# Two-layer mixer trunk with a dense and a mixture-of-experts feed-forward

A Trainium2 kernel in Tile, and a series of changes to it. Each change is traced through the code, then its result is given.

Weights stream through four static `raw` buffers; each half is split by the scalar engine into `hi` and by the vector engine into `lo`, in rings of seven, and `passes` multiplies the pairs into PSUM banks. In `moe` the last expert runs first as `e_last`; the other seven are sorted by token count, and `choose` enters one of five `ranked` orders or, for overfull experts, the loop in `general`. `run` works item by item: `up` of the current step, `finish` of the step before, then `turned`, while `down` pops queued gather and `add` pieces from `bits`. Token-sized tiles share six `t8` slots, `xset` holds two sets of gathered blocks, and results are summed into `acc`, which is normalised into `out`. Accesses to each tile are tracked in code order, and that tracking orders the engines and the DMAs.

## The inputs

The reference program's inputs, by name, type and shape:

~~~text
x: float32 [1, 256, 1024]
c: float32 [1, 1024]
w_ada: float32 [2, 1024, 6144]
b_ada: float32 [2, 6144]
w_in: float32 [2, 1024, 9224]
b_gates: float32 [2, 8]
conv_qk: float32 [2, 4, 2048]
hn_gain: float32 [2, 1024]
conv_short: float32 [2, 3, 1024]
w_out: float32 [2, 1024, 1024]
ln_g: float32 [2, 2, 1024]
ln_b: float32 [2, 2, 1024]
dense_w13: float32 [1, 1024, 7168]
dense_w2: float32 [1, 3584, 1024]
w_router: float32 [1, 1024, 8]
moe_w13: float32 [1, 8, 1024, 7168]
moe_w2: float32 [1, 8, 3584, 1024]
~~~

## The kernel

This version passes the check below. Parts that the changes do not touch are left out, as marked.

~~~python
from collections import deque
from contextlib import ExitStack
import concourse.bass as bass
import concourse.tile as tile
from concourse import mybir
from concourse._compat import with_exitstack
from concourse.masks import make_identity
F32 = mybir.dt.float32
F32R = mybir.dt.float32r
BF = mybir.dt.bfloat16
I32 = mybir.dt.int32
AF = mybir.ActivationFunctionType
OP = mybir.AluOpType
AX = mybir.AxisListType
IN_ORDER = {mybir.EngineType.DVE, mybir.EngineType.Activation}
D = 1024
S = 256
H = 4
DH = 256
FF = 3584
NE = 8
KC = D // 128
STEPS = FF // 512
ALPHA = 4.0 ** 0.25
EPS = 1e-5
OFF = 1000.0
NRAW = 4
NHI = 7
AHEAD = 4
BETW = 3
NR = NE - 1
C_QK, C_V, C_O, C_IG, C_FG = 0, 2048, 3072, 4096, 4100
C_CB, C_CC, C_CX, C_GA, C_GB = 4104, 5128, 6152, 7176, 8200
SH_A, SC_A, G_A, SH_F, SC_F, G_F = range(6)
@with_exitstack
def trunk(ctx: ExitStack, tc: tile.TileContext, x, c, w_ada, b_ada, w_in, b_gates, conv_qk,
          hn_gain, conv_short, w_out, ln_g, ln_b, dense_w13, dense_w2, w_router, moe_w13,
          moe_w2, out):
    nc = tc.nc
    V, A, T, G = nc.vector, nc.scalar, nc.tensor, nc.gpsimd
    const = ctx.enter_context(tc.tile_pool(name="const", bufs=1))
    wts = ctx.enter_context(tc.tile_pool(name="wts", bufs=1))
    big = ctx.enter_context(tc.tile_pool(name="big", bufs=6))
    half = ctx.enter_context(tc.tile_pool(name="half", bufs=5))
    rows = ctx.enter_context(tc.tile_pool(name="rows", bufs=1))
    small = ctx.enter_context(tc.tile_pool(name="small", bufs=2))
    before_moe = ctx.enter_context(ExitStack())
    dense = before_moe.enter_context(tc.tile_pool(name="dense", bufs=1))
    psum = ctx.enter_context(tc.tile_pool(name="psum", bufs=8, space=bass.MemoryType.PSUM))
    def bank(shape=(128, 512), name="bank"):
        return psum.tile(list(shape), F32, tag="bank", name=name)
    def t8(name, dt=F32):
        return big.tile([128, KC, S], dt, tag="t8", name=name)
    def tok8(name, dt=F32):
        return big.tile([128, 2, D], dt, tag="t8", name=name)
    def h4(name, dt=F32, shape=(128, 4, S)):
        return half.tile(list(shape), dt, tag="h4", name=name)
    def bcast(src, n):
        return bass.AP(tensor=src.tensor, offset=src.offset, ap=[[0, 128], [1, n]])
    def split(hi, lo, src):
        A.copy(hi, src)
        V.tensor_tensor(lo, src, hi.bitcast(F32), op=OP.subtract)
    turns = {}
    def turn(name, n, dt, size):
        if name not in turns:
            turns[name] = [0, [wts.tile([128, size], dt, name=f"{name}{i}") for i in range(n)]]
        t = turns[name]
        t[0] += 1
        return t[1][t[0] % n]
    def load(src):
        raw = turn("raw", NRAW, F32, 2048).rearrange("p (a b) -> p a b", a=src.shape[1])
        nc.sync.dma_start(raw, src)
        return raw
    def convert(raw, later=False):
        a = raw.shape[1]
        hi = turn("hi", NHI, F32R, 1024).rearrange("p (a b) -> p a b", a=a)
        lo = turn("lo", NHI, F32R, 1024).rearrange("p (a b) -> p a b", a=a)
        A.copy(hi, raw)
        if not later:
            V.tensor_tensor(lo, raw, hi.bitcast(F32), op=OP.subtract)
        return (hi, lo, raw) if later else (hi, lo)
    def halves(raw):
        n = raw.shape[1] // 2
        return [raw[:, i * n:i * n + n] for i in range(2)]
    plan, loaded, made = deque(), deque(), deque()
    def next_half():
        load_ahead(1)
        return convert(loaded.popleft(), True)
    def low(hi, lo, raw):
        V.tensor_tensor(lo, raw, hi.bitcast(F32), op=OP.subtract)
        return hi, lo
    def load_ahead(n):
        while len(loaded) < n and plan:
            loaded.extend(halves(load(plan.popleft())))
    def convert_ahead(n):
        while len(made) < n and (loaded or plan):
            load_ahead(1)
            made.append(convert(loaded.popleft()))
    def state():
        return [list(q) for q in (plan, loaded, made)], {k: t[0] for k, t in turns.items()}
    def restore(st):
        for q, old in zip((plan, loaded, made), st[0]):
            q.clear()
            q.extend(old)
        for k, n in st[1].items():
            turns[k][0] = n
    lead = [0]
    def unit():
        for _ in range(2):
            convert_ahead(1)
            yield made.popleft()
            convert_ahead(lead[0])
    def two_units():
        return [hl for _ in range(2) for hl in unit()]
    def cols(w, c0):
        return [w[:, kh * 4:kh * 4 + 4, c0:c0 + 512] for kh in range(2)]
    def rows_of(w, k0, n=2):
        return [w[:, k0 + 2 * u:k0 + 2 * u + 2, :] for u in range(n)]
    def kview(w):
        return w.rearrange("(c p) n -> p c n", p=128)
    ident = const.tile([128, 128], F32, name="ident")
    make_identity(nc, ident)
    both = const.tile([128, 64], F32, name="both")
    V.tensor_tensor(both, ident[:, 0:64], ident[:, 64:128], op=OP.add)
    ones = const.tile([128, 128], F32, name="ones")
    V.memset(ones, 1.0)
    neghalf = const.tile([128, 1], F32, name="neghalf")
    V.memset(neghalf, -0.5)
    cT = const.tile([128, 8], F32, name="cT")
    nc.scalar.dma_start(cT, c[0].rearrange("(p j) -> p j", j=8))
    cond = const.tile([128, 8], F32, name="cond")
# ... lines 132 to 134 left out
    def rows_to_cols(t, n, srcs):
        r = small.tile([128, 512], F32, tag="hf", bufs=2, name="prow")[0:n, 0:128]
        for d, src in srcs:
            nc.scalar.dma_start(r[d], src)
        pt = bank()
        T.transpose(pt[:, 0:n], r, ident[0:n, 0:n])
        A.copy(t, pt[:, 0:n])
    badaT = const.tile([128, 96], F32, name="badaT")
    rows_to_cols(badaT, 96, [(slice(0, 96), b_ada.rearrange("l (s p) -> (l s) p", p=128))])
    prm = [const.tile([128, 128], F32, name=f"prm{l}") for l in range(2)]
    bg = const.tile([64, 2], F32, name="bg")
# ... lines 146 to 157 left out
    def lng_col(l, i):
        b = 96 + l * 16 + i * 8
        return prm[0][:, b:b + 8], prm[1][:, b:b + 8]
    wr = const.tile([128, KC, NE], F32, name="wr")
    wada = [w_ada[l].rearrange("(p j) n -> p j n", j=8) for l in range(2)]
    in_order = [False]
    def behind(ins):
        if in_order[0]:
            tc.keep_in_program_order(ins)
    def ada_acc(l, s, hf, accs=None):
        c0 = s * D + hf * 512
        acc = accs or [dense.tile([128, 512], F32, tag=f"acc{i}", bufs=2 - i, name=f"acc{i}") for i in range(2)]
# ... lines 170 to 180 left out
        return accs
    def ada_col(l, s, dst, plus, hf, accs=None):
        acc = ada_acc(l, s, hf, accs)
        def then():
# ... lines 185 to 197 left out
        def then():
            pt = bank()
            T.matmul(pt, ones, acc, start=True, stop=True)
            V.scalar_tensor_tensor(d, pt, 1.0, d, op0=OP.add, op1=OP.add)
        return then
    tasks, second = [], []
    def background(more=True):
        while second:
            second.pop(0)()
        if more and tasks:
            second.append(tasks.pop(0)())
    def background_all():
        while tasks or second:
            background()
    def col_tasks(l, s, plus):
        dst = small.tile([128, 8], F32, tag="adac", bufs=4, name="adac")
        tasks.extend([lambda hf=hf: ada_col(l, s, dst, plus, hf) for hf in range(2)])
        return dst
    def row_tasks(l, s):
        dst = (rows if s == G_F else dense).tile([128, D], F32, tag="g1", name="g1")
        tasks.extend([lambda hf=hf: ada_row(l, s, dst, hf) for hf in range(2)])
        return dst
    def rsqrt_eps(dst, var):
        t = small.tile([128, 1], F32, tag="ve", bufs=4, name="ve")
        V.tensor_scalar(t, var, EPS, None, op0=OP.add)
        G.tensor_tensor(dst, t, neghalf, op=OP.pow)
    def stats(st, r, hf):
        V.bn_stats(st[:, hf, :], r[:, hf])
    def mean_rstd(st):
        mv = small.tile([128, 2], F32, tag="mv", name="mv")
        V.bn_aggr(mv, st)
        rstd = small.tile([128, 1], F32, tag="rstd", name="rstd")
        rsqrt_eps(rstd, mv[:, 1:2])
        return mv, rstd
    class Norm:
        def __init__(self, tb, y, xA, g1):
            self.tb, self.y, self.xA, self.g1 = tb, y, xA, g1
            self.r = h4("r", F32, (128, 2, 512))
            self.st = small.tile([128, 2, 6], F32, tag="st", name="st")
        def half(self, hf):
            s, r = slice(hf * 512, hf * 512 + 512), self.r
            V.tensor_tensor(r[:, hf], self.y[hf], self.g1[:, s], op=OP.mult)
            V.tensor_tensor(r[:, hf], r[:, hf], self.xA[:, self.tb, s], op=OP.add)
            stats(self.st, r, hf)
        def rstd(self):
            self.mv = mean_rstd(self.st)
        def out(self, z):
            mv, rstd = self.mv
            V.tensor_scalar(z[:, self.tb, :], self.r.rearrange("p a b -> p (a b)"), mv[:, 0:1], rstd,
                            op0=OP.subtract, op1=OP.mult)
    def ln_rows(l, i, scale=None):
        g = h4("lng", F32, (128, D))
        b = h4("lnb", F32, (128, D))
        nc.scalar.dma_start(g, bcast(ln_g[l, i], D))
        nc.scalar.dma_start(b, bcast(ln_b[l, i], D))
        if scale is not None:
            A.mul(g, g, scale)
            A.mul(b, b, scale)
        return g, b
    def residual(z, g, b):
        xA = tok8("xA")
        for tb in range(2):
            tc.keep_in_program_order(G.tensor_tensor(xA[:, tb], z[:, tb], g, op=OP.mult))
            G.tensor_tensor(xA[:, tb], xA[:, tb], b, op=OP.add)
        return xA
    def fold(l, i, sc1, sh):
        g, b = lng_col(l, i)
        Gc = small.tile([128, 8], F32, tag="Gc", name="Gc")
        Bc = small.tile([128, 8], F32, tag="Bc", name="Bc")
        V.tensor_tensor(Gc, g, sc1, op=OP.mult)
        V.tensor_tensor(Bc, b, sc1, op=OP.mult)
        V.tensor_tensor(Bc, Bc, sh, op=OP.add)
        return Gc, Bc
    def affine_tile(n, m):
        return small.tile([128, 512], F32, tag="hf", bufs=2, name="hf").rearrange("p (a b) -> p a b", a=n)[:, :, 0:m]
    def affine(dst, src, g, b, on_act):
        if on_act:
            A.activation(dst, src, AF.Identity, bias=b, scale=g)
        else:
            V.tensor_scalar(dst, src, g, b, op0=OP.mult, op1=OP.add)
    def z_turned(tb, z, q):
        pt = bank((128, 4, 128))
        for cc in range(4):
            ch = q * 4 + cc
            T.transpose(pt[:, cc], z[:, tb, ch * 128:ch * 128 + 128], ident)
        return pt
    def h_parts(tb, q, pt, Gc, Bc, hi, lo, on_act):
        t = affine_tile(4, 128)
        for cc in range(4):
            ch = q * 4 + cc
            affine(t[:, cc], pt[:, cc], Gc[:, ch:ch + 1], Bc[:, ch:ch + 1], on_act)
        cs, s = slice(q * 4, q * 4 + 4), slice(tb * 128, tb * 128 + 128)
        split(hi[:, cs, s], lo[:, cs, s], t)
    def make_h(tb, z, Gc, Bc, hi, lo):
        pts = [z_turned(tb, z, q) for q in range(2)]
        for q in range(2):
            h_parts(tb, q, pts[q], Gc, Bc, hi, lo, q == 0)
# ... lines 295 to 320 left out
    def group_banks():
        return [bank((128, 2, S), name="grp") for _ in range(2)]
# ... lines 323 to 333 left out
    def group(hi, lo):
        out_ = group_banks()
        for kh in range(2):
            group_half(out_, hi, lo, kh)
        return out_
    def passes(o, ahi, alo, whi, wlo, start, stop):
        T.matmul(o, ahi, whi, start=start, stop=False)
        T.matmul(o, alo, whi, start=False, stop=False)
        T.matmul(o, ahi, wlo, start=False, stop=stop)
# ... lines 343 to 351 left out
    def gates(mix, l, win, hi, lo):
# ... lines 353 to 356 left out
        grow = mix.tile([36, S], F32, name="grow")
        G.memset(grow, 0.0)
        gr = mix.tile([128, KC, 8], F32, name="graw")
# ... lines 360 to 368 left out
        f, e, bb, r = (mix.tile([4, S], F32, name=n) for n in ("gf", "ge", "gb", "gr"))
        M = f
# ... lines 371 to 382 left out
        gcol = mix.tile([128, 2, 36], F32, name="gcol")
        def then():
            pc = bank((128, 2, 36))
            for tb in range(2):
                T.transpose(pc[:, tb], grow[:, tb * 128:tb * 128 + 128], ident[0:36, 0:36])
            V.tensor_copy(gcol, pc)
# ... lines 389 to 401 left out
    def head_scores(mix, h, q, k, M, gcol):
        pM = bank()
        T.matmul(pM[:, 0:S], ident[0:H, h:h + 1].to_broadcast([H, 128]), M, start=True, stop=True)
        W = mix.tile([128, 384], F32, tag="W", bufs=2, name="W")
# ... lines 406 to 416 left out
        P = mix.tile([128, 384], F32, tag="P", bufs=2, name="P")
        V.scalar_tensor_tensor(P, ps[:, 0:384], DH ** -0.5, W, op0=OP.mult, op1=OP.mult)
        return P
    def head_num(mix, v_ext, h, P, gcol):
        hms = []
        for tb in range(2):
# ... lines 423 to 429 left out
            d = mix.tile([128, 2], F32, tag="den", bufs=2, name="den")
# ... lines 431 to 434 left out
            hm = mix.tile([128, DH], F32, tag="hm", bufs=4, name="hm")
            A.activation(hm, pn[:, 0:DH], AF.Copy, scale=d[:, 0:1])
            st = mix.tile([128, 6], F32, tag="hst", bufs=2, name="hst")
            V.bn_stats(st, hm)
            mv = mix.tile([128, 2], F32, tag="hmv", bufs=2, name="hmv")
            V.bn_aggr(mv, st)
            rstd = mix.tile([128, 1], F32, tag="hrs", bufs=2, name="hrs")
# ... lines 442 to 445 left out
    def head_out(h, hms, hmT):
        pt = bank((128, 2, S))
        for tb in range(2):
            for c in range(2):
                T.transpose(pt[:, c, tb * 128:tb * 128 + 128], hms[tb][:, c * 128:c * 128 + 128], ident)
        A.copy(hmT[:, 2 * h:2 * h + 2, :], pt)
    @with_exitstack
    def mixer(ctx, l, z, norms, Gc, Bc, xA, g1):
        mix = ctx.enter_context(tc.tile_pool(name=f"mix{l}", bufs=1))
        cpads = [mix.tile([128, 2, S + 3], F32, name=f"cpad{i}") for i in range(2)]
        upads = [mix.tile([128, 2, S + 2], F32, name=f"upad{i}") for i in range(1)]
# ... lines 457 to 460 left out
        v_ext = mix.tile([128, 2, H, DH + 1], F32, name="v_ext")
# ... lines 462 to 464 left out
        def v_passes(pv, tb, k, whi, wlo):
            ts = slice(tb * 128, tb * 128 + 128)
            passes(pv, hi[:, k, ts], lo[:, k, ts], whi[:, k % 2], wlo[:, k % 2], k == 0, k == KC - 1)
        def v_out(pv, cg, tb):
            A.copy(v_ext[:, tb, 2 * cg:2 * cg + 2, 0:DH], pv)
# ... lines 470 to 589 left out
        return [Norm(tb, y[tb], xA, g1) for tb in range(2)], gb
    def ffn(norms, gb, Gc, Bc, l, g1):
        z = tok8("z")
        hi, lo = t8("h_hi", F32R), t8("h_lo", F32R)
        y = []
        def down(j, ghi, glo):
            if j == 0:
                y.extend([bank() for _ in range(2)] for _ in range(2))
            if j < STEPS - 1:
                for u in range(2):
                    for i, hl in enumerate(unit()):
                        proj_units(y, [hl], 2 * u + i, ghi, glo, j == 0 and u == 0 and i == 0, False)
            else:
                parts = two_units()
                convert_ahead(2)
                proj_units(y, parts, 0, ghi, glo, False, True)
# ... lines 606 to 652 left out
        down(*prev)
        gb = ln_rows(l, 1, ALPHA)
        return [Norm(tb, y[tb], xA, g1) for tb in range(2)], gb
    @with_exitstack
    def moe(ctx, norms, gb, Gc, Bc, l, g1):
        order_ = ExitStack()
        order_.enter_context(tc.manual_schedule(engines=IN_ORDER | {mybir.EngineType.Pool}))
        z, hf = tok8("z"), t8("hf")
        def h_out(tb, q, pt, on_act):
            for cc in range(4):
                ch = q * 4 + cc
                affine(hf[:, ch, tb * 128:tb * 128 + 128], pt[:, cc], Gc[:, ch:ch + 1], Bc[:, ch:ch + 1], on_act)
        n0, n1 = norms
        for i in range(2):
            n0.half(i)
        n0.rstd()
        n0.out(z)
        for i in range(2):
            n1.half(i)
        n1.rstd()
        pts = [z_turned(0, z, q) for q in range(2)]
        for q in range(2):
            h_out(0, q, pts[q], True)
        ws = [next_half() for _ in range(2)]
        n1.out(z)
        before_moe.close()
        const = ctx.enter_context(tc.tile_pool(name="mconst", bufs=1))
        small = ctx.enter_context(tc.tile_pool(name="msmall", bufs=2))
        xgs = ctx.enter_context(tc.tile_pool(name="xgs", bufs=1))
        iota8 = const.tile([128, 2, NE], F32, name="iota8")
        G.iota(iota8, pattern=[[0, 2], [1, NE]], base=0, channel_multiplier=0, allow_small_or_imprecise_dtypes=True)
        slots = [const.tile([128, 128], F32, name=f"slots{i}") for i in range(3)]
        for i in range(2):
            G.iota(slots[i], pattern=[[1, 128]], base=128 * i - int(OFF), channel_multiplier=0,
                   allow_small_or_imprecise_dtypes=True)
        G.iota(slots[2].rearrange("p (a b) -> p a b", a=2), pattern=[[0, 2], [1, 64]], base=-int(OFF),
               channel_multiplier=0, allow_small_or_imprecise_dtypes=True)
        before = const.tile([128, 128], BF, name="before")
        V.memset(before, 1.0)
        G.affine_select(before, before, pattern=[[1, 128]], compare_op=OP.is_gt, fill=0.0, base=0,
                        channel_multiplier=-1)
        ones_b = const.tile([128, 128], BF, name="ones_b")
        V.memset(ones_b, 1.0)
        lgT = small.tile([NE, S], F32, tag="lgT", bufs=1, name="lgT")
        def logits(tb):
            pl, ts = bank(), slice(tb * 128, tb * 128 + 128)
            for k in range(KC):
                T.matmul(pl[0:NE, 0:128], wr[:, k], hf[:, k, ts], start=k == 0, stop=k == KC - 1)
            return pl
        pls = [logits(0)]
# ... lines 703 to 713 left out
        def r8(name, n=NE, dt=F32):
            return const.tile([128, 2, n], dt, name=name)
# ... lines 716 to 737 left out
        def col(t, e):
            return t[:, :, e:e + 1]
        ints = const.tile([128, NE], I32, name="ints")
        cnt = const.tile([128, NE], F32, name="cnt")
        V.tensor_copy(cnt, pp[:, 2])
        def order():
            key = const.tile([128, NR], F32, name="key")
            V.scalar_tensor_tensor(key, cnt[:, 0:NR], float(NE), iota8[:, 0, 0:NR], op0=OP.mult, op1=OP.subtract)
            above = const.tile([128, NR, NR], F32, name="above")
            V.tensor_tensor(above, key[:, None, :].to_broadcast([128, NR, NR]),
                            key[:, :, None].to_broadcast([128, NR, NR]), op=OP.is_gt)
            rank = const.tile([128, NR], F32, name="rank")
            V.tensor_reduce(rank, above, axis=AX.X, op=OP.add)
            sel_r = const.tile([128, NR, NR], F32, name="sel_r")
            V.tensor_tensor(sel_r, rank[:, None, :].to_broadcast([128, NR, NR]),
                            iota8[:, 0, 0:NR][:, :, None].to_broadcast([128, NR, NR]), op=OP.is_equal)
            def ranked(src, dst):
                t = small.tile([128, NR, NR], F32, tag="rk", name="rk")
                V.tensor_tensor(t, sel_r, src[:, None, 0:NR].to_broadcast([128, NR, NR]), op=OP.mult)
                V.tensor_reduce(dst, t, axis=AX.X, op=OP.add)
            eid = const.tile([128, NR], F32, name="eid")
            ranked(iota8[:, 0], eid)
            V.tensor_copy(ints[:, 0:NR], eid)
            cs = const.tile([128, NR], F32, name="cs")
            ranked(cnt, cs)
            over = const.tile([128, 3], F32, name="over")
            V.tensor_scalar(over[:, 0:1], cnt[:, NR:NE], 128.0, None, op0=OP.is_gt)
            V.tensor_scalar(over[:, 1:2], cs[:, 0:1], 192.0, None, op0=OP.is_gt)
            V.tensor_scalar(over[:, 2:3], cs[:, 1:2], 128.0, None, op0=OP.is_gt)
            most = const.tile([128, 1], F32, name="most")
            V.tensor_reduce(most, over, axis=AX.X, op=OP.max)
            heavy = const.tile([128, 1], F32, name="heavy")
            V.tensor_scalar(heavy, cs[:, 0:1], 128.0, None, op0=OP.is_gt)
            light = const.tile([128, 1], F32, name="light")
            V.tensor_scalar(light, heavy, -1.0, 1.0, op0=OP.mult, op1=OP.add)
            few = const.tile([128, 2], F32, name="few")
            for i, n in enumerate((5, 3)):
                V.tensor_scalar(few[:, i:i + 1], cs[:, NR - n:NR - n + 1], 64.0, None, op0=OP.is_gt)
            V.scalar_tensor_tensor(few[:, 0:1], few[:, 0:1], heavy, few[:, 1:2], op0=OP.mult, op1=OP.add)
            V.scalar_tensor_tensor(few[:, 0:1], light, 3.0, few[:, 0:1], op0=OP.mult, op1=OP.add)
            V.scalar_tensor_tensor(most, most, 5.0, few[:, 0:1], op0=OP.mult, op1=OP.add)
            V.tensor_copy(ints[:, NR:NE], most)
            for tb in range(2):
                ranked(pos[:, tb], pos_r[:, tb])
                ranked(gate[:, tb], gate_r[:, tb])
            for dst, src, o0, o6 in ((pos_x, pos_r, -128.0, -64.0), (gate_x, gate_r, 0.0, 0.0)):
                V.tensor_scalar(dst, col(src, 0), o0, heavy, op0=OP.add, op1=OP.mult)
                t = small.tile([128, 2, 1], F32, tag="px", name="px")
                V.tensor_scalar(t, col(src, NR - 1), o6, light, op0=OP.add, op1=OP.mult)
                V.tensor_tensor(dst, dst, t, op=OP.add)
        bits, sets = deque(), {}
        def xset(odd):
            odd %= 2
            if odd not in sets:
                lo_pool, tag = ((big, "t8"), (xgs, "xg"))[odd]
                sets[odd] = (big.tile([128, 2 * D], F32R, tag="t8", name="x_hi"),
                             lo_pool.tile([128, 2 * D], F32R, tag=tag, name="x_lo"))
            return sets[odd]
        def narrow(pieces):
            return pieces[0][2] is slots[2]
        def places(blocks, dt):
            Dm = small.tile([128, 2, len(blocks), 128], dt, tag="Dm", bufs=1, name="Dm")
            for tb in range(2):
                for i, pieces in enumerate(blocks):
                    w = 64 if narrow(pieces) else 128
                    for c, (pc, gc, slot) in enumerate(pieces):
                        V.tensor_scalar(Dm[:, tb, i, c * w:c * w + w], slot[:, 0:w], pc[:, tb], None, op0=OP.is_equal)
            return [Dm[:, tb].rearrange("p n s -> p (n s)") for tb in range(2)]
        def xviews(odd, n):
            return [t.rearrange("p (k n s) -> p k n s", k=KC, s=128)[:, :, 0:n] for t in xset(odd)]
        def gather_z(block, odd):
            Dm, (hi, lo) = places([[block]], F32), xviews(odd, 1)
            for c2 in range(KC // 2):
                t = affine_tile(2, 128)
                cs = slice(2 * c2, 2 * c2 + 2)
                for i2 in range(2):
                    ch = 2 * c2 + i2
                    pt = bank((128, 128))
                    for tb in range(2):
                        T.matmul(pt, z[:, tb, ch * 128:ch * 128 + 128], Dm[tb], start=tb == 0, stop=tb == 1)
                    affine(t[:, i2], pt, Gc[:, ch:ch + 1], Bc[:, ch:ch + 1], i2 == 0)
                split(hi[:, cs, 0], lo[:, cs, 0], t)
            return hi[:, :, 0], lo[:, :, 0], block
        def gather(blocks, odd, spread=True):
            n = len(blocks)
            Dm, xs = places(blocks, F32R), xviews(odd, n)
            alike = [narrow(pieces) for pieces in blocks]
            runs = [slice(0, n)] if len(set(alike)) == 1 else [slice(i, i + 1) for i in range(n)]
            def channel(ch):
                pt = bank((128, 2, n, 128))
                for o, h in enumerate((hhi, hlo)):
                    for tb in range(2):
                        T.matmul(pt[:, o].rearrange("p n s -> p (n s)"), h[:, tb, ch * 128:ch * 128 + 128], Dm[tb],
                                 start=tb == 0, stop=tb == 1)
                copy = A.copy if ch % 2 == 0 else V.tensor_copy
                for r in runs:
                    for c, d in enumerate(xs):
                        if alike[r.start]:
                            copy(d[:, ch, r].rearrange("p n (o s) -> p n o s", o=2),
                                 pt[:, :, r, c * 64:c * 64 + 64].rearrange("p o n s -> p n o s"))
                        else:
                            copy(d[:, ch, r], pt[:, c, r])
            def channels(c2):
                for ch in (2 * c2, 2 * c2 + 1):
                    channel(ch)
            bits.extend([lambda c2=c2: channels(c2) for c2 in range(KC // 2)])
            if not spread:
                bits_left(0)
            out_ = []
            for i, pieces in enumerate(blocks):
                if narrow(pieces):
                    out_ += [(d[:, :, i], None, pc) for d, pc in zip(xs, pieces)]
                else:
                    out_.append((*(d[:, :, i] for d in xs), pieces[0]))
            return out_
        def back(block):
            pc, gc, slot = block
            pt = bank()
            for tb in range(2):
                t = small.tile([128, 128], F32, tag="Gt", name="Gt")
                V.tensor_scalar(t, slot, pc[:, tb], gc[:, tb], op0=OP.is_equal, op1=OP.mult)
                T.transpose(pt[:, tb * 128:tb * 128 + 128], t, ident)
            gs = small.tile([128, 1], F32, tag="gs", bufs=4, name="gs")
            V.tensor_reduce(gs, pt[:, 0:S], axis=AX.X, op=OP.add)
            DT = small.tile([128, S], F32R, tag="DT", bufs=3, name="DT")
            V.tensor_scalar(DT, pt[:, 0:S], 0.0, None, op0=OP.is_gt)
            return gs, DT
        def block_passes(o, hi, lo, whi, wlo, start, stop):
            if lo is None:
                T.matmul(o, hi, whi, start=start, stop=False)
                T.matmul(o, hi, wlo, start=False, stop=stop)
            else:
                passes(o, hi, lo, whi, wlo, start, stop)
        def up(j, xs):
            s = [small.tile([128, 512], F32, tag="ms", bufs=4, name="ms") for _ in xs]
            for c0 in (j * 512, FF + j * 512):
                parts = two_units() if len(xs) > 1 else (hl for _ in range(2) for hl in unit())
                for i, (hi, lo, bl) in enumerate(xs):
                    src, dst = bank(), s[i]
                    for k2, (whi, wlo) in enumerate(parts):
                        for kk in range(2):
                            k = k2 * 2 + kk
                            block_passes(src, hi[:, k], None if lo is None else lo[:, k], whi[:, kk], wlo[:, kk],
                                         k == 0, k == KC - 1)
                    if c0 == FF + j * 512:
                        V.tensor_tensor(dst, src, dst, op=OP.mult)
                    elif lo is None:
                        t = small.tile([128, 512], F32, tag="ms", bufs=4, name="mt")[0:64]
                        A.copy(t, src[64:128])
                        V.tensor_tensor(t, src[0:64], t, op=OP.add)
                        for n in range(2):
# ... lines 889 to 892 left out
        def turned(xs, s):
            out_ = []
            for i, (hi, lo, bl) in enumerate(xs):
                n = 64 if lo is None else 128
                pt = bank((128, 4, n))
                for cc in range(4):
                    sc = s[i][:, cc * 128:cc * 128 + 128]
                    if lo is None:
                        T.matmul(pt[:, cc], sc, both, start=True, stop=True)
                    else:
                        T.transpose(pt[:, cc], sc, ident)
                ghi = small.tile([128, 4, 128], F32R, tag="mg_hi", bufs=3, name="mg_hi")
                if lo is None:
                    split(ghi[:, :, 0:64], ghi[:, :, 64:128], pt)
                    out_.append((ghi, None))
                else:
                    glo = small.tile([128, 4, 128], F32R, tag="mg_lo", bufs=2, name="mg_lo")
                    split(ghi, glo, pt)
                    out_.append((ghi, glo))
            return out_
        def down(j, ys, gs_):
            for u in range(2):
                for kk, (whi, wlo) in enumerate(unit()):
                    for y, (ghi, glo) in zip(ys, gs_):
                        cc = 2 * u + kk
                        for hf_ in range(2):
                            hs = slice(hf_ * 512, hf_ * 512 + 512)
                            block_passes(y[hf_], ghi[:, cc], None if glo is None else glo[:, cc], whi[:, 0, hs],
                                         wlo[:, 0, hs], j == 0 and cc == 0, j == STEPS - 1 and cc == 3)
                    if bits:
                        bits.popleft()()
        def combine(y, gs, DT):
            yhi = h4("y_hi", F32R, (128, 2, 512))
            ylo = h4("y_lo", F32R, (128, 2, 512))
            for hf_ in range(2):
                t = small.tile([128, 512], F32, tag="ms", bufs=4, name="yf")
                V.scalar_tensor_tensor(t, y[hf_], gs, g1[:, hf_ * 512:hf_ * 512 + 512], op0=OP.mult, op1=OP.mult)
                split(yhi[:, hf_], ylo[:, hf_], t)
            def add(tb):
                for hf_ in range(2):
                    po = bank()
                    ts = slice(tb * 128, tb * 128 + 128)
                    T.matmul(po, DT[:, ts], yhi[:, hf_], start=True, stop=False)
                    T.matmul(po, DT[:, ts], ylo[:, hf_], start=False, stop=True)
                    a = acc[:, tb, hf_ * 512:hf_ * 512 + 512]
                    V.tensor_tensor(a, po, a, op=OP.add)
            bits.extend([lambda: add(0), lambda: add(1)])
        def bits_left(n):
            while len(bits) > n:
                bits.popleft()()
        def dyn(w, e):
            return w[0][bass.ds(e, 1)].rearrange("o (c p) n -> p (o c) n", p=128)
        last = NE - 1
        class Expert:
            def __init__(self, w, xs):
                self.w, self.xs, self.ys, self.bk = w, xs, [], []
        def finish(ex, j, gs_):
            if j == 0:
                ex.ys.extend([bank(), bank()] for _ in gs_)
            down(j, ex.ys, gs_)
            if j == STEPS - 1:
                for y, b_ in zip(ex.ys, ex.bk):
                    bits_left(2)
                    combine(y, *b_)
        def run(items, at):
            prev = None
            for ex, j in items:
                s = up(j, ex.xs)
                background()
                if prev:
                    finish(*prev)
                prev = (ex, j, turned(ex.xs, s))
                if j == 1:
                    ex.bk.extend(back(bl) for _, _, bl in ex.xs)
                if (ex, j) in at:
                    at[ex, j]()
            finish(*prev)
            bits_left(0)
        def steps_of(*exs):
            return [(ex, j) for ex in exs for j in range(STEPS)]
        x_last = [gather_z((col(pos, last), col(gate, last), slots[0]), 0)]
        convert_ahead(NHI)
        order_.close()
        V.tensor_tensor(e2, m[1], m[0], op=OP.subtract)
        A.activation(e2, e2, AF.Exp)
        V.tensor_scalar(p[1], e2, 1.0, None, op0=OP.add)
# ... lines 979 to 983 left out
        gate0 = r8("gate0")
        V.tensor_copy(gate0, gate)
        order()
        hhi, hlo = tok8("h_hi", F32R), tok8("h_lo", F32R)
        for tb in range(2):
            for q in range(2):
                pt = bank((128, 4, 128))
                for cc in range(4):
                    T.transpose(pt[:, cc], hf[:, q * 4 + cc, tb * 128:tb * 128 + 128], ident)
                ds = slice(q * 512, q * 512 + 512)
                split(hhi[:, tb, ds], hlo[:, tb, ds], pt.rearrange("p a b -> p (a b)"))
        acc = residual(z, *gb)
        regs = [nc.values_load(ints[0:1, r:r + 1], engines=[mybir.EngineType.SP], min_val=0, max_val=last)
                for r in range(NR)]
        w_r = [(dyn(moe_w13, r), dyn(moe_w2, r)) for r in regs]
        def ranked_block(r):
            return col(pos_r, r), col(gate_r, r), slots[0]
        def first_and_last():
            return gather([[ranked_block(0)], [(pos_x, gate_x, slots[2]), (*ranked_block(NR - 1)[0:2], slots[2])]], 1)
        x_first = []
        e_last = Expert(None, x_last)
        run(steps_of(e_last), {(e_last, 2): lambda: x_first.extend(first_and_last())})
        plan.extend(ffn_units([(w_r[0], 0), (w_r[NR - 1], 0)])[0:NHI // 2 + NRAW])
        convert_ahead(NHI)
        load_ahead(2 * NRAW)
        early = state()
        def follow(items, at):
            restore(early)
            lead[0] = 2
            plan.extend(ffn_units([(ex.w, j) for ex, j in items])[NHI // 2 + NRAW:])
            run(items, at)
        def ranked(x_0, x_6, narrow, between):
            xs = [x_0] + [[] for _ in range(NR - 2)] + [x_6]
            ex = [Expert(w, x) for w, x in zip(w_r, xs)]
            light = steps_of(*ex[:NR - 1 - between:-1])
            items = []
            for j in range(STEPS):
                items += [(ex[0], j)] + light[j * between:j * between + between]
            items += steps_of(*ex[NR - 1 - between:0:-1])
            rs, at, before, groups = list(range(NR - 2, 0, -1)), {}, (ex[-1], 3), 0
            while rs:
                blocks, first = [], rs[0]
                while rs and len(blocks) < 2:
                    n = 2 if rs[0] > NR - narrow else 1
                    blocks.append([rs.pop(0) for _ in range(n)])
                def fetch(blocks=blocks, odd=groups):
                    got = gather([[(*ranked_block(r)[0:2], slots[2 if r >= NR - narrow else 0]) for r in b]
                                  for b in blocks], odd)
                    for r, x in zip((r for b in blocks for r in b), got):
                        ex[r].xs.append(x)
                at[before] = fetch
                before, groups = (ex[(rs or [0])[0] + 1], 2), groups + 1
            follow(items, at)
        def general():
            for q in (plan, loaded, made):
                q.clear()
            ctr = const.tile([128, 1], F32, name="ctr")
            V.memset(ctr, 0.0)
            V.memset(gate0[:, :, last:NE], 0.0)
            with tc.For_i(0, NE, 1) as e:
                one = small.tile([128, 2, NE], F32, tag="one", name="one")
                V.tensor_scalar(one, iota8, ctr, None, op0=OP.is_equal)
                pg = small.tile([128, 3, 2, 1], F32, tag="pg", name="pg")
                for i, src in enumerate((pos, gate0, gate)):
                    t = small.tile([128, 2, NE], F32, tag="one2", name="one2")
                    V.tensor_tensor(t, one, src, op=OP.mult)
                    V.tensor_reduce(pg[:, i], t, axis=AX.X, op=OP.add)
                V.tensor_scalar(ctr, ctr, 1.0, None, op0=OP.add)
                bls = [(pg[:, 0], pg[:, 1 + i], slots[i]) for i in range(2)]
                xs = gather([[bl] for bl in bls], 0, False)
                ys = []
                plan.extend(ffn_units([((dyn(moe_w13, e), dyn(moe_w2, e)), j) for j in range(STEPS)], 0))
                for j in range(STEPS):
                    gs_ = turned(xs, up(j, xs))
                    if j == 0:
                        ys = [[bank(), bank()] for _ in bls]
                    down(j, ys, gs_)
                for y, bl in zip(ys, bls):
                    combine(y, *back(bl))
                    bits_left(0)
        x0, xx, x6 = x_first
        choice = nc.values_load(ints[0:1, NR:NE], min_val=0, max_val=9)
        ways = [lambda: ranked([x0, xx], [x6], 5, BETW), lambda: ranked([x0, xx], [x6], 3, 3),
                lambda: ranked([x0, xx], [x6], 1, 2), lambda: ranked([x0], [x6], 3, 1),
                lambda: ranked([x0], [xx, x6], 1, 1), general]
        def choose(n):
            if n == len(ways) - 1:
                ways[n]()
            else:
                with tc.If(choice < n + 1) as cond_:
                    ways[n]()
                with cond_.Else():
                    choose(n + 1)
        choose(0)
        g, b = ln_rows(l, 1)
        for tb in range(2):
            r = acc[:, tb].rearrange("p (a b) -> p a b", a=2)
            st = small.tile([128, 2, 6], F32, tag="fst", name="fst")
            for hf_ in range(2):
                stats(st, r, hf_)
            mv, rstd = mean_rstd(st)
            nm = small.tile([128, 1], F32, tag="nm", name="nm")
            V.scalar_tensor_tensor(nm, mv[:, 0:1], -1.0, rstd, op0=OP.mult, op1=OP.mult)
            for hf_ in range(2):
                hs = slice(hf_ * 512, hf_ * 512 + 512)
                o = acc[:, tb, hs]
                A.activation(o, o, AF.Identity, bias=nm, scale=rstd)
                V.tensor_tensor(o, o, g[:, hs], op=OP.mult)
                V.tensor_tensor(o, o, b[:, hs], op=OP.add)
                nc.sync.dma_start(out[0].rearrange("(t p) d -> p t d", p=128)[:, tb, hs], o)
    def ffn_units(steps, lag=1):
        out_ = []
        for i in range(len(steps) + lag):
            if i < len(steps):
                (w13, _), j = steps[i]
                out_ += cols(w13, j * 512) + cols(w13, FF + j * 512)
            if i >= lag:
                (_, w2), j = steps[i - lag]
                out_ += rows_of(w2, j * 4)
        return out_
    def layer_units(w13, w2):
        return ffn_units([((kview(w13), kview(w2)), j) for j in range(STEPS)])
    def mixer_units(l):
        win = kview(w_in[l])
        out_ = [u for cg in range(2) for u in cols(win, C_V + cg * 512)]
        out_ += [u for gi in range(4) for u in cols(win, C_QK + gi * 512)]
        out_ += [u for h2 in range(2) for c0 in (C_CC, C_CX, C_CB, C_GB, C_O, C_GA) for u in cols(win, c0 + h2 * 512)]
        return out_ + rows_of(kview(w_out[l]), 0, 4)
    def expect_start(kh):
        us = mixer_units(0)
        plan.extend([us[kh], us[2 + kh], us[4 + kh]])
        if kh == 1:
            plan.extend(us[6:])
            plan.extend(layer_units(dense_w13[0], dense_w2[0]))
            plan.extend(mixer_units(1))
            plan.extend(layer_units(moe_w13[0, NE - 1], moe_w2[0, NE - 1]))
    sh0, sc0 = (small.tile([128, 8], F32, tag="adac", bufs=4, name="adac") for _ in range(2))
    def cond_half(hf):
        parts = []
        for s, dst, plus in ((SH_A, sh0, 0.0), (SC_A, sc0, 1.0)):
            a = h4("accs", F32, (128, 2, 512))
            parts.append(ada_col(0, s, dst, plus, hf, [a[:, 0], a[:, 1]]))
        for then in parts:
            then()
    def first_residual(z):
        xA = tok8("xA")
        V.tensor_scalar(xA, z, ALPHA, None, op0=OP.mult)
        return xA
# ... lines 1132 to 1151 left out
_INS = ['x', 'c', 'w_ada', 'b_ada', 'w_in', 'b_gates', 'conv_qk', 'hn_gain', 'conv_short', 'w_out', 'ln_g',
        'ln_b', 'dense_w13', 'dense_w2', 'w_router', 'moe_w13', 'moe_w2']
_OUTS = [((1, 256, 1024), 'float32')]
def kernel(**inputs):
# ... lines 1156 to 1162 left out
    for name in _INS:
        a = _np.ascontiguousarray(inputs[name])
        arrays[f"in_{name}_dram"] = a
        args.append(nc.dram_tensor(f"in_{name}_dram", a.shape, _mybir.dt.from_np(a.dtype), kind="ExternalInput").ap())
    for i, (shape, dtype) in enumerate(_OUTS):
        dt = _mybir.dt.from_np(_np.dtype(dtype))
        args.append(nc.dram_tensor(f"out_{i}_dram", shape, dt, kind="ExternalOutput").ap())
# ... lines 1170 to 1175 left out
~~~

## The check

Each version is built for the chip and then run in the instruction-level simulator with its race detector on. The run must end, and the outputs must be finite and agree with the reference within bounds. A version can fail by a data race (a PSUM bank conflict among them), a semaphore race, a deadlock, NaN or inf, wrong values, a read of memory that it has not written, or a refusal by the build. The simulator fills memory that was never written with NaN and refuses most reads of bytes that still belong to an earlier tile. Tile gives a tile its slot at its first write; tiles of one tag take their slots in the order in which the code first writes them, while other ready work may be reordered; a deadlock over slots is found when the kernel is built.

## Change 1, to the kernel above

~~~diff
--- before.py
+++ after.py
@@ -28,6 +28,8 @@
 NHI = 7
 AHEAD = 4
 BETW = 3
+SPARE = 0
+LEAD = 1
 NR = NE - 1
 C_QK, C_V, C_O, C_IG, C_FG = 0, 2048, 3072, 4096, 4100
 C_CB, C_CC, C_CX, C_GA, C_GB = 4104, 5128, 6152, 7176, 8200
@@ -67,8 +69,8 @@
         t = turns[name]
         t[0] += 1
         return t[1][t[0] % n]
-    def load(src):
-        raw = turn("raw", NRAW, F32, 2048).rearrange("p (a b) -> p a b", a=src.shape[1])
+    def load(src, raw=None):
+        raw = (turn("raw", NRAW, F32, 2048) if raw is None else raw).rearrange("p (a b) -> p a b", a=src.shape[1])
         nc.sync.dma_start(raw, src)
         return raw
     def convert(raw, later=False):
@@ -674,6 +676,9 @@
         for q in range(2):
             h_out(0, q, pts[q], True)
         ws = [next_half() for _ in range(2)]
+        load_ahead(2 * NRAW)
+        for _ in range(SPARE):
+            loaded.extend(halves(load(plan.popleft(), big.tile([128, 2 * D], F32, tag="t8", name="raw"))))
         n1.out(z)
         before_moe.close()
         const = ctx.enter_context(tc.tile_pool(name="mconst", bufs=1))
@@ -825,7 +830,7 @@
             runs = [slice(0, n)] if len(set(alike)) == 1 else [slice(i, i + 1) for i in range(n)]
             def channel(ch):
                 pt = bank((128, 2, n, 128))
-                for o, h in enumerate((hhi, hlo)):
+                for o, h in enumerate(h_parts_):
                     for tb in range(2):
                         T.matmul(pt[:, o].rearrange("p n s -> p (n s)"), h[:, tb, ch * 128:ch * 128 + 128], Dm[tb],
                                  start=tb == 0, stop=tb == 1)
@@ -934,7 +939,7 @@
                     ts = slice(tb * 128, tb * 128 + 128)
                     T.matmul(po, DT[:, ts], yhi[:, hf_], start=True, stop=False)
                     T.matmul(po, DT[:, ts], ylo[:, hf_], start=False, stop=True)
-                    a = acc[:, tb, hf_ * 512:hf_ * 512 + 512]
+                    a = accs[0][:, tb, hf_ * 512:hf_ * 512 + 512]
                     V.tensor_tensor(a, po, a, op=OP.add)
             bits.extend([lambda: add(0), lambda: add(1)])
         def bits_left(n):
@@ -984,15 +989,6 @@
         gate0 = r8("gate0")
         V.tensor_copy(gate0, gate)
         order()
-        hhi, hlo = tok8("h_hi", F32R), tok8("h_lo", F32R)
-        for tb in range(2):
-            for q in range(2):
-                pt = bank((128, 4, 128))
-                for cc in range(4):
-                    T.transpose(pt[:, cc], hf[:, q * 4 + cc, tb * 128:tb * 128 + 128], ident)
-                ds = slice(q * 512, q * 512 + 512)
-                split(hhi[:, tb, ds], hlo[:, tb, ds], pt.rearrange("p a b -> p (a b)"))
-        acc = residual(z, *gb)
         regs = [nc.values_load(ints[0:1, r:r + 1], engines=[mybir.EngineType.SP], min_val=0, max_val=last)
                 for r in range(NR)]
         w_r = [(dyn(moe_w13, r), dyn(moe_w2, r)) for r in regs]
@@ -1000,16 +996,29 @@
             return col(pos_r, r), col(gate_r, r), slots[0]
         def first_and_last():
             return gather([[ranked_block(0)], [(pos_x, gate_x, slots[2]), (*ranked_block(NR - 1)[0:2], slots[2])]], 1)
-        x_first = []
+        h_parts_, x_first = [], []
+        def tokens():
+            hhi, hlo = tok8("h_hi", F32R), tok8("h_lo", F32R)
+            for tb in range(2):
+                for q in range(2):
+                    pt = bank((128, 4, 128))
+                    for cc in range(4):
+                        T.transpose(pt[:, cc], hf[:, q * 4 + cc, tb * 128:tb * 128 + 128], ident)
+                    ds = slice(q * 512, q * 512 + 512)
+                    split(hhi[:, tb, ds], hlo[:, tb, ds], pt.rearrange("p a b -> p (a b)"))
+            acc = residual(z, *gb)
+            h_parts_.extend((hhi, hlo))
+            return acc
+        accs = []
         e_last = Expert(None, x_last)
-        run(steps_of(e_last), {(e_last, 2): lambda: x_first.extend(first_and_last())})
+        run(steps_of(e_last), {(e_last, 1): lambda: accs.append(tokens()), (e_last, 2): lambda: x_first.extend(first_and_last())})
         plan.extend(ffn_units([(w_r[0], 0), (w_r[NR - 1], 0)])[0:NHI // 2 + NRAW])
         convert_ahead(NHI)
         load_ahead(2 * NRAW)
         early = state()
         def follow(items, at):
             restore(early)
-            lead[0] = 2
+            lead[0] = LEAD
             plan.extend(ffn_units([(ex.w, j) for ex, j in items])[NHI // 2 + NRAW:])
             run(items, at)
         def ranked(x_0, x_6, narrow, between):
@@ -1075,6 +1084,7 @@
                 with cond_.Else():
                     choose(n + 1)
         choose(0)
+        acc, = accs
         g, b = ln_rows(l, 1)
         for tb in range(2):
             r = acc[:, tb].rearrange("p (a b) -> p a b", a=2)
~~~

The change moves the building of `h_hi`, `h_lo` and the residual into `tokens()`, run after step 1 of `e_last`, adds an earlier `load_ahead(2 * NRAW)`, and sets `lead[0]` to 1. Two things are to be checked: whether the `raw` buffers that `ws` still needs for `low` keep their contents past that `load_ahead`, and whether the six `t8` slots free in the order `tokens()` needs.

`next_half()` calls `convert` with `later=True`: `A.copy(hi, raw)` is issued at once, while `lo` is left to `low`, which subtracts `hi` from the same `raw`. `turn("raw", NRAW, F32, 2048)` cycles through 4 buffers of two halves. `load_ahead(2 * NRAW)` stands directly after the `ws` line, ahead of any `low` on `ws`, and returns with at least 8 halves queued behind `ws`. If load n filled the later half of `ws`, load n+4 has been issued into the same buffer. Accesses are ordered in code order: the DMA waits for `A.copy` and `low` waits for the DMA. No race arises, and `lo` becomes the block of load n+4 minus the old `hi`.

At `tokens()` the tiles `z`, `hf`, `x_hi`, `x_lo`, `h_hi` and `h_lo` fill six `t8` slots. `xA` takes the slot of `hf` after the transposes; `x_hi` of `xset(1)`, queued at step 2, takes that of `z` after `residual`. This place holds.

`passes` multiplies `ahi` by `whi` plus `wlo`, now a foreign weight block: finite, wrong output.

Verdict: it gives wrong values.

Result: the version gave wrong values.

~~~text
output 0 (1, 256, 1024): relative error 3.166e-02 (under 2e-2 is asked for); farthest at (0, 8, 919): -0.3676934242248535 for -0.7709248661994934
~~~

## Change 2, to the kernel above

This one passes the check and is taken as given; some later changes start from it.

~~~diff
--- before.py
+++ after.py
@@ -940,6 +940,23 @@
         def bits_left(n):
             while len(bits) > n:
                 bits.popleft()()
+        def last_norm():
+            raw = turn("raw", NRAW, F32, 2048)
+            g, b = raw[:, 0:D], raw[:, D:2 * D]
+            nc.sync.dma_start(g, bcast(ln_g[l, 1], D))
+            nc.sync.dma_start(b, bcast(ln_b[l, 1], D))
+            for tb in range(2):
+                st = small.tile([128, 2, 6], F32, tag="fst", name="fst")
+                r = acc[:, tb].rearrange("p (a b) -> p a b", a=2)
+                for hf_ in range(2):
+                    stats(st, r, hf_)
+                mv, rstd = mean_rstd(st)
+                for hf_ in range(2):
+                    hs = slice(hf_ * 512, hf_ * 512 + 512)
+                    o = acc[:, tb, hs]
+                    V.scalar_tensor_tensor(o, o, mv[:, 0:1], g[:, hs], op0=OP.subtract, op1=OP.mult)
+                    V.scalar_tensor_tensor(o, o, rstd, b[:, hs], op0=OP.mult, op1=OP.add)
+                    nc.sync.dma_start(out[0].rearrange("(t p) d -> p t d", p=128)[:, tb, hs], o)
         def dyn(w, e):
             return w[0][bass.ds(e, 1)].rearrange("o (c p) n -> p (o c) n", p=128)
         last = NE - 1
~~~

## Change 3, to the kernel above

~~~diff
--- before.py
+++ after.py
@@ -837,10 +837,7 @@
                                  pt[:, :, r, c * 64:c * 64 + 64].rearrange("p o n s -> p n o s"))
                         else:
                             copy(d[:, ch, r], pt[:, c, r])
-            def channels(c2):
-                for ch in (2 * c2, 2 * c2 + 1):
-                    channel(ch)
-            bits.extend([lambda c2=c2: channels(c2) for c2 in range(KC // 2)])
+            bits.extend([lambda ch=ch: channel(ch) for ch in range(KC)])
             if not spread:
                 bits_left(0)
             out_ = []
~~~

The change queues the gather as eight entries of `bits`, one `channel` each, in place of four entries of two channels. Two things are to be checked: whether all eight entries have run before the first `up` that reads the gathered `x_hi` and `x_lo`, and whether `bits_left(2)` in `finish` still bounds the pending `add` entries so that the `y_hi`, `y_lo` and `DT` slots suffice.

`down` reaches `if bits:` four times a call. `first_and_last` queues 8 entries at `(e_last, 2)`; the `finish` calls in items 3 and 4 pop them, and only the next `run` reads the blocks. In `ranked` the fetch at `(ex[-1], 3)` meets empty `bits`, and at least three items follow before the next expert: 12 pops for 8 entries. Later fetches stand at step 2 of an expert, after the `finish` in step 1 has popped the `add` entries left over; steps 3 to 6 give 16 pops. `general` passes `spread=False` and drains at once.

`bits_left(2)` precedes each `combine`, and a `combine` appends its two `add` entries together. The two entries left belong to at most one earlier `combine`, so 2 + 2 of 5 `h4` slots are used. A two-block expert holds two `DT` tiles and its neighbour one. The gather is gone before an expert ends, so its `add` entries are popped in the `finish` after its own, before `back` at the next expert's step 1. Three slots suffice.

Verdict: it passes the check.

Result: the version passed the check.

## Change 4, on top of change 2

~~~diff
--- before.py
+++ after.py
@@ -27,7 +27,7 @@
 NRAW = 4
 NHI = 7
 AHEAD = 4
-BETW = 3
+LEAD = 1
 NR = NE - 1
 C_QK, C_V, C_O, C_IG, C_FG = 0, 2048, 3072, 4096, 4100
 C_CB, C_CC, C_CX, C_GA, C_GB = 4104, 5128, 6152, 7176, 8200
@@ -837,10 +837,7 @@
                                  pt[:, :, r, c * 64:c * 64 + 64].rearrange("p o n s -> p n o s"))
                         else:
                             copy(d[:, ch, r], pt[:, c, r])
-            def channels(c2):
-                for ch in (2 * c2, 2 * c2 + 1):
-                    channel(ch)
-            bits.extend([lambda c2=c2: channels(c2) for c2 in range(KC // 2)])
+            bits.extend([lambda ch=ch: channel(ch) for ch in range(KC)])
             if not spread:
                 bits_left(0)
             out_ = []
@@ -859,7 +856,7 @@
                 T.transpose(pt[:, tb * 128:tb * 128 + 128], t, ident)
             gs = small.tile([128, 1], F32, tag="gs", bufs=4, name="gs")
             V.tensor_reduce(gs, pt[:, 0:S], axis=AX.X, op=OP.add)
-            DT = small.tile([128, S], F32R, tag="DT", bufs=3, name="DT")
+            DT = small.tile([128, S], F32, tag="DT", bufs=3, name="DT")
             V.tensor_scalar(DT, pt[:, 0:S], 0.0, None, op0=OP.is_gt)
             return gs, DT
         def block_passes(o, hi, lo, whi, wlo, start, stop):
@@ -922,21 +919,17 @@
                     if bits:
                         bits.popleft()()
         def combine(y, gs, DT):
-            yhi = h4("y_hi", F32R, (128, 2, 512))
-            ylo = h4("y_lo", F32R, (128, 2, 512))
+            ys = h4("ys", F32, (128, 2, 512))
             for hf_ in range(2):
-                t = small.tile([128, 512], F32, tag="ms", bufs=4, name="yf")
-                V.scalar_tensor_tensor(t, y[hf_], gs, g1[:, hf_ * 512:hf_ * 512 + 512], op0=OP.mult, op1=OP.mult)
-                split(yhi[:, hf_], ylo[:, hf_], t)
-            def add(tb):
-                for hf_ in range(2):
+                V.scalar_tensor_tensor(ys[:, hf_], y[hf_], gs, g1[:, hf_ * 512:hf_ * 512 + 512], op0=OP.mult,
+                                       op1=OP.mult)
+            def add(tb, hf_):
+                if True:
                     po = bank()
-                    ts = slice(tb * 128, tb * 128 + 128)
-                    T.matmul(po, DT[:, ts], yhi[:, hf_], start=True, stop=False)
-                    T.matmul(po, DT[:, ts], ylo[:, hf_], start=False, stop=True)
+                    T.matmul(po, DT[:, tb * 128:tb * 128 + 128], ys[:, hf_], start=True, stop=True)
                     a = acc[:, tb, hf_ * 512:hf_ * 512 + 512]
                     V.tensor_tensor(a, po, a, op=OP.add)
-            bits.extend([lambda: add(0), lambda: add(1)])
+            bits.extend([lambda tb=tb, hf_=hf_: add(tb, hf_) for tb in range(2) for hf_ in range(2)])
         def bits_left(n):
             while len(bits) > n:
                 bits.popleft()()
@@ -969,7 +962,7 @@
             down(j, ex.ys, gs_)
             if j == STEPS - 1:
                 for y, b_ in zip(ex.ys, ex.bk):
-                    bits_left(2)
+                    bits_left(4)
                     combine(y, *b_)
         def run(items, at):
             prev = None
@@ -1026,17 +1019,15 @@
         early = state()
         def follow(items, at):
             restore(early)
-            lead[0] = 2
+            lead[0] = LEAD
             plan.extend(ffn_units([(ex.w, j) for ex, j in items])[NHI // 2 + NRAW:])
             run(items, at)
-        def ranked(x_0, x_6, narrow, between):
+        def ranked(x_0, x_6, narrow):
             xs = [x_0] + [[] for _ in range(NR - 2)] + [x_6]
             ex = [Expert(w, x) for w, x in zip(w_r, xs)]
-            light = steps_of(*ex[:NR - 1 - between:-1])
-            items = []
+            items = steps_of(*ex[:0:-1])
             for j in range(STEPS):
-                items += [(ex[0], j)] + light[j * between:j * between + between]
-            items += steps_of(*ex[NR - 1 - between:0:-1])
+                items.insert(int(j * (narrow / 2 + 2)) + j, (ex[0], j))
             rs, at, before, groups = list(range(NR - 2, 0, -1)), {}, (ex[-1], 3), 0
             while rs:
                 blocks, first = [], rs[0]
@@ -1078,11 +1069,12 @@
                 for y, bl in zip(ys, bls):
                     combine(y, *back(bl))
                     bits_left(0)
+            last_norm()
         x0, xx, x6 = x_first
         choice = nc.values_load(ints[0:1, NR:NE], min_val=0, max_val=9)
-        ways = [lambda: ranked([x0, xx], [x6], 5, BETW), lambda: ranked([x0, xx], [x6], 3, 3),
-                lambda: ranked([x0, xx], [x6], 1, 2), lambda: ranked([x0], [x6], 3, 1),
-                lambda: ranked([x0], [xx, x6], 1, 1), general]
+        ways = [lambda: ranked([x0, xx], [x6], 5), lambda: ranked([x0, xx], [x6], 3),
+                lambda: ranked([x0, xx], [x6], 1), lambda: ranked([x0], [x6], 3),
+                lambda: ranked([x0], [xx, x6], 1), general]
         def choose(n):
             if n == len(ways) - 1:
                 ways[n]()
@@ -1092,22 +1084,6 @@
                 with cond_.Else():
                     choose(n + 1)
         choose(0)
-        g, b = ln_rows(l, 1)
-        for tb in range(2):
-            r = acc[:, tb].rearrange("p (a b) -> p a b", a=2)
-            st = small.tile([128, 2, 6], F32, tag="fst", name="fst")
-            for hf_ in range(2):
-                stats(st, r, hf_)
-            mv, rstd = mean_rstd(st)
-            nm = small.tile([128, 1], F32, tag="nm", name="nm")
-            V.scalar_tensor_tensor(nm, mv[:, 0:1], -1.0, rstd, op0=OP.mult, op1=OP.mult)
-            for hf_ in range(2):
-                hs = slice(hf_ * 512, hf_ * 512 + 512)
-                o = acc[:, tb, hs]
-                A.activation(o, o, AF.Identity, bias=nm, scale=rstd)
-                V.tensor_tensor(o, o, g[:, hs], op=OP.mult)
-                V.tensor_tensor(o, o, b[:, hs], op=OP.add)
-                nc.sync.dma_start(out[0].rearrange("(t p) d -> p t d", p=128)[:, tb, hs], o)
     def ffn_units(steps, lag=1):
         out_ = []
         for i in range(len(steps) + lag):
~~~

The change combines with one F32 matmul per half, queues `bits` in smaller pieces, reorders the items of `ranked`, and replaces the closing normalisation after `choose(0)` by `last_norm` in `general`. Two things are to be checked: whether `xset(1)` keeps the blocks of `ex[0]` until its last `up` in the new order, and whether every entry of `ways` writes all of `out`.

The 42 steps of `ex[6]` down to `ex[1]` put `(ex[r], j)` at index 7·(6−r)+j. `items.insert(int(j * (narrow / 2 + 2)) + j, (ex[0], j))` places `(ex[0], 6)` behind 27, 21 or 15 of them for `narrow` 5, 3 and 1. Group 1 refills `xset(1)` and is queued at `(ex[2], 2)`, `(ex[3], 2)` or `(ex[4], 2)`: index 30, 23 or 16. Every `up` of `ex[0]` comes earlier, so its blocks are kept.

The lines removed after `choose(0)` stored both `tb` and both halves to `out`. That store now sits in `last_norm`, which is called at the end of `general`. The first five `ways` are `ranked`, whose last line is `follow(items, at)`; it leaves the sum in `acc`. `general` is entered for `choice` of 5 or more, which needs `most` = 1: a count above 128, 192 or 128 in `over`. With counts inside those bounds a `ranked` branch runs and `out` is never stored. All 256 × 1024 elements keep the simulator's NaN.

Verdict: it produces NaN or inf.

Result: the version produced NaN or inf.

~~~text
output 0 (1, 256, 1024): relative error nan (under 2e-2 is asked for); farthest at (0, 0, 0): nan for 0.7477442026138306; 262144 of 262144 elements are not finite
~~~

## Change 5, on top of change 2

~~~diff
--- before.py
+++ after.py
@@ -27,7 +27,9 @@
 NRAW = 4
 NHI = 7
 AHEAD = 4
-BETW = 3
+BETW = 5
+SPARE = 2
+LEAD = 1
 NR = NE - 1
 C_QK, C_V, C_O, C_IG, C_FG = 0, 2048, 3072, 4096, 4100
 C_CB, C_CC, C_CX, C_GA, C_GB = 4104, 5128, 6152, 7176, 8200
@@ -67,8 +69,8 @@
         t = turns[name]
         t[0] += 1
         return t[1][t[0] % n]
-    def load(src):
-        raw = turn("raw", NRAW, F32, 2048).rearrange("p (a b) -> p a b", a=src.shape[1])
+    def load(src, raw=None):
+        raw = (turn("raw", NRAW, F32, 2048) if raw is None else raw).rearrange("p (a b) -> p a b", a=src.shape[1])
         nc.sync.dma_start(raw, src)
         return raw
     def convert(raw, later=False):
@@ -837,10 +839,7 @@
                                  pt[:, :, r, c * 64:c * 64 + 64].rearrange("p o n s -> p n o s"))
                         else:
                             copy(d[:, ch, r], pt[:, c, r])
-            def channels(c2):
-                for ch in (2 * c2, 2 * c2 + 1):
-                    channel(ch)
-            bits.extend([lambda c2=c2: channels(c2) for c2 in range(KC // 2)])
+            bits.extend([lambda ch=ch: channel(ch) for ch in range(KC)])
             if not spread:
                 bits_left(0)
             out_ = []
@@ -859,7 +858,7 @@
                 T.transpose(pt[:, tb * 128:tb * 128 + 128], t, ident)
             gs = small.tile([128, 1], F32, tag="gs", bufs=4, name="gs")
             V.tensor_reduce(gs, pt[:, 0:S], axis=AX.X, op=OP.add)
-            DT = small.tile([128, S], F32R, tag="DT", bufs=3, name="DT")
+            DT = small.tile([128, S], F32, tag="DT", bufs=3, name="DT")
             V.tensor_scalar(DT, pt[:, 0:S], 0.0, None, op0=OP.is_gt)
             return gs, DT
         def block_passes(o, hi, lo, whi, wlo, start, stop):
@@ -922,21 +921,17 @@
                     if bits:
                         bits.popleft()()
         def combine(y, gs, DT):
-            yhi = h4("y_hi", F32R, (128, 2, 512))
-            ylo = h4("y_lo", F32R, (128, 2, 512))
+            ys = h4("ys", F32, (128, 2, 512))
             for hf_ in range(2):
-                t = small.tile([128, 512], F32, tag="ms", bufs=4, name="yf")
-                V.scalar_tensor_tensor(t, y[hf_], gs, g1[:, hf_ * 512:hf_ * 512 + 512], op0=OP.mult, op1=OP.mult)
-                split(yhi[:, hf_], ylo[:, hf_], t)
-            def add(tb):
-                for hf_ in range(2):
+                V.scalar_tensor_tensor(ys[:, hf_], y[hf_], gs, g1[:, hf_ * 512:hf_ * 512 + 512], op0=OP.mult,
+                                       op1=OP.mult)
+            def add(tb, hf_):
+                if True:
                     po = bank()
-                    ts = slice(tb * 128, tb * 128 + 128)
-                    T.matmul(po, DT[:, ts], yhi[:, hf_], start=True, stop=False)
-                    T.matmul(po, DT[:, ts], ylo[:, hf_], start=False, stop=True)
+                    T.matmul(po, DT[:, tb * 128:tb * 128 + 128], ys[:, hf_], start=True, stop=True)
                     a = acc[:, tb, hf_ * 512:hf_ * 512 + 512]
                     V.tensor_tensor(a, po, a, op=OP.add)
-            bits.extend([lambda: add(0), lambda: add(1)])
+            bits.extend([lambda tb=tb, hf_=hf_: add(tb, hf_) for tb in range(2) for hf_ in range(2)])
         def bits_left(n):
             while len(bits) > n:
                 bits.popleft()()
@@ -969,7 +964,7 @@
             down(j, ex.ys, gs_)
             if j == STEPS - 1:
                 for y, b_ in zip(ex.ys, ex.bk):
-                    bits_left(2)
+                    bits_left(4)
                     combine(y, *b_)
         def run(items, at):
             prev = None
@@ -1026,17 +1021,15 @@
         early = state()
         def follow(items, at):
             restore(early)
-            lead[0] = 2
+            lead[0] = LEAD
             plan.extend(ffn_units([(ex.w, j) for ex, j in items])[NHI // 2 + NRAW:])
             run(items, at)
-        def ranked(x_0, x_6, narrow, between):
+        def ranked(x_0, x_6, narrow):
             xs = [x_0] + [[] for _ in range(NR - 2)] + [x_6]
             ex = [Expert(w, x) for w, x in zip(w_r, xs)]
-            light = steps_of(*ex[:NR - 1 - between:-1])
-            items = []
+            items = steps_of(*ex[:0:-1])
             for j in range(STEPS):
-                items += [(ex[0], j)] + light[j * between:j * between + between]
-            items += steps_of(*ex[NR - 1 - between:0:-1])
+                items.insert(int(j * (narrow / 2 + 2)) + j, (ex[0], j))
             rs, at, before, groups = list(range(NR - 2, 0, -1)), {}, (ex[-1], 3), 0
             while rs:
                 blocks, first = [], rs[0]
@@ -1051,6 +1044,7 @@
                 at[before] = fetch
                 before, groups = (ex[(rs or [0])[0] + 1], 2), groups + 1
             follow(items, at)
+            last_norm()
         def general():
             for q in (plan, loaded, made):
                 q.clear()
@@ -1078,11 +1072,12 @@
                 for y, bl in zip(ys, bls):
                     combine(y, *back(bl))
                     bits_left(0)
+            last_norm()
         x0, xx, x6 = x_first
         choice = nc.values_load(ints[0:1, NR:NE], min_val=0, max_val=9)
-        ways = [lambda: ranked([x0, xx], [x6], 5, BETW), lambda: ranked([x0, xx], [x6], 3, 3),
-                lambda: ranked([x0, xx], [x6], 1, 2), lambda: ranked([x0], [x6], 3, 1),
-                lambda: ranked([x0], [xx, x6], 1, 1), general]
+        ways = [lambda: ranked([x0, xx], [x6], 5), lambda: ranked([x0, xx], [x6], 3),
+                lambda: ranked([x0, xx], [x6], 1), lambda: ranked([x0], [x6], 3),
+                lambda: ranked([x0], [xx, x6], 1), general]
         def choose(n):
             if n == len(ways) - 1:
                 ways[n]()
@@ -1092,22 +1087,6 @@
                 with cond_.Else():
                     choose(n + 1)
         choose(0)
-        g, b = ln_rows(l, 1)
-        for tb in range(2):
-            r = acc[:, tb].rearrange("p (a b) -> p a b", a=2)
-            st = small.tile([128, 2, 6], F32, tag="fst", name="fst")
-            for hf_ in range(2):
-                stats(st, r, hf_)
-            mv, rstd = mean_rstd(st)
-            nm = small.tile([128, 1], F32, tag="nm", name="nm")
-            V.scalar_tensor_tensor(nm, mv[:, 0:1], -1.0, rstd, op0=OP.mult, op1=OP.mult)
-            for hf_ in range(2):
-                hs = slice(hf_ * 512, hf_ * 512 + 512)
-                o = acc[:, tb, hs]
-                A.activation(o, o, AF.Identity, bias=nm, scale=rstd)
-                V.tensor_tensor(o, o, g[:, hs], op=OP.mult)
-                V.tensor_tensor(o, o, b[:, hs], op=OP.add)
-                nc.sync.dma_start(out[0].rearrange("(t p) d -> p t d", p=128)[:, tb, hs], o)
     def ffn_units(steps, lag=1):
         out_ = []
         for i in range(len(steps) + lag):
~~~

The change combines with one F32 matmul per half, queues `bits` in smaller pieces, reorders the items of `ranked`, and moves the closing normalisation into `last_norm`, called by `ranked` and `general`. Two things are to be checked: whether every `add` into `acc` precedes `last_norm` on each of `ways`, and whether `xset(1)` keeps the blocks of `ex[0]` until its last `up`.

Each `combine` appends four `add` entries. `run` closes with `finish(*prev)` and `bits_left(0)`, which issues every one; `follow` ends in `run`, and `last_norm()` stands behind it in `ranked`. The adds of `e_last` are issued by its own `run`, before `choose(0)`. In `general`, `bits_left(0)` follows each `combine` inside `tc.For_i`, and `last_norm()` stands after the loop. The adds write `acc` and `stats` reads it, so tracking of that tile keeps the order. `choose` enters one of six ways, each ending in `last_norm`, whose 2 × 2 stores cover 256 × 1024 elements.

Among the steps of `ex[6]` to `ex[1]`, `(ex[r], j)` has index 7·(6−r)+j. `(ex[0], 6)` is inserted behind 27, 21 or 15 of them for `narrow` 5, 3 and 1. The refill of `xset(1)` is queued at `(ex[2], 2)`, `(ex[3], 2)` or `(ex[4], 2)`, index 30, 23 or 16, so each last `up` of `ex[0]` precedes it. Items 0 and 1 remain `(ex[0], 0)` and `(ex[6], 0)`, matching the units loaded early.

Verdict: it passes the check.

Result: the version passed the check.

## Change 6, on top of change 5

~~~diff
--- before.py
+++ after.py
@@ -27,8 +27,6 @@
 NRAW = 4
 NHI = 7
 AHEAD = 4
-BETW = 5
-SPARE = 2
 LEAD = 1
 NR = NE - 1
 C_QK, C_V, C_O, C_IG, C_FG = 0, 2048, 3072, 4096, 4100
@@ -69,8 +67,8 @@
         t = turns[name]
         t[0] += 1
         return t[1][t[0] % n]
-    def load(src, raw=None):
-        raw = (turn("raw", NRAW, F32, 2048) if raw is None else raw).rearrange("p (a b) -> p a b", a=src.shape[1])
+    def load(src):
+        raw = turn("raw", NRAW, F32, 2048).rearrange("p (a b) -> p a b", a=src.shape[1])
         nc.sync.dma_start(raw, src)
         return raw
     def convert(raw, later=False):
@@ -1012,9 +1010,22 @@
             return col(pos_r, r), col(gate_r, r), slots[0]
         def first_and_last():
             return gather([[ranked_block(0)], [(pos_x, gate_x, slots[2]), (*ranked_block(NR - 1)[0:2], slots[2])]], 1)
-        x_first = []
+        h_parts_, x_first = [], []
+        def tokens():
+            hhi, hlo = tok8("h_hi", F32R), tok8("h_lo", F32R)
+            for tb in range(2):
+                for q in range(2):
+                    pt = bank((128, 4, 128))
+                    for cc in range(4):
+                        T.transpose(pt[:, cc], hf[:, q * 4 + cc, tb * 128:tb * 128 + 128], ident)
+                    ds = slice(q * 512, q * 512 + 512)
+                    split(hhi[:, tb, ds], hlo[:, tb, ds], pt.rearrange("p a b -> p (a b)"))
+            acc = residual(z, *gb)
+            h_parts_.extend((hhi, hlo))
+            return acc
+        accs = []
         e_last = Expert(None, x_last)
-        run(steps_of(e_last), {(e_last, 2): lambda: x_first.extend(first_and_last())})
+        run(steps_of(e_last), {(e_last, 1): lambda: accs.append(tokens()), (e_last, 2): lambda: x_first.extend(first_and_last())})
         plan.extend(ffn_units([(w_r[0], 0), (w_r[NR - 1], 0)])[0:NHI // 2 + NRAW])
         convert_ahead(NHI)
         load_ahead(2 * NRAW)
~~~

The change adds `tokens()`, called after step 1 of `e_last`, which transposes `hf` into `h_hi` and `h_lo` and computes a residual from `z`, and drops two constants and the `raw` argument of `load`. Two things are to be checked: whether `gather`, `combine` and `last_norm` use the intended `hhi`, `hlo` and `acc`, and whether the six `t8` slots suffice for every tile live up to that call.

`gather` loops over `(hhi, hlo)`, and `combine` and `last_norm` name `acc`; all three are bound in `moe` before `run`. `tokens()` binds locals of the same names, so the values used are the intended ones, and the first `h_hi`, `h_lo` and `xA` stay live for every later `channel` and `add`.

`hf` is last read by the transposes in `tokens()`, which need four banks and no `t8` slot, so the first `xA` gets its slot. The six slots are then held by `h_hi`, `h_lo`, `xA`, `z`, and `x_hi` and `x_lo` of `xset(0)`, read by `e_last` through step 6 and written again by the first fetch of `ranked`. `tokens()` first writes `h_hi`, `h_lo`, `xA` again, in that order. Of the holders, `z` would be freed by the second `residual`; that writes the new `xA`, two places behind the new `h_hi`, which waits for a slot.

The four transpose banks wait on `split`. `e_last` holds 2 banks for its sums, and two `channel` banks wait for `x_hi` of `xset(1)`, also behind in `t8`. That makes 8: the third `channel` gets no bank, `e_last` cannot end, and the circle is closed.

Verdict: it deadlocks.

Result: the version deadlocked.

~~~text
DeadlockException: Deadlock detected!
Tile h_hi_8267 (needed by I-8274, InstTensorCopy from kernel.py::61) is waiting for a slot of tag 't8' of pool 'big' (bufs=6); all of that tag's slots are held by h_hi_7969, h_lo_7970, xA_7999, x_hi_7850, x_lo_7851, z_7691.
Tile bank_8544 (needed by I-8545, InstMatmult from kernel.py::830) is waiting for a slot of tag 'bank' (without tag= or offset=, a tile's tag is its name) of pool 'psum' (bufs=8); all of that tag's slots are held by bank_8211, bank_8212, bank_8269, bank_8276, bank_8283, bank_8290, bank_8509, bank_8526.
If the tiles on a line above must be live at the same time, raise bufs= for their tag or give some of them another tag.
  line 1177, in kernel: with _tile.TileContext(nc) as tc:
~~~
